# A change to a kernel

A Trainium2 kernel in raw Bass. Each change is traced through the code before it is run; then its result is given, and at the end why.

## The inputs

From the reference program:

~~~python
D_MODEL = 1024
BATCH = 1
SEQ = 512
DEPTH = 2
DEC_BATCH = 8
DEC_SEQ = 4
PAST_LEN = 2048
PAGE_SIZE = 128
N_MIXERS = 2
N_LRU_LAYERS = (DEPTH + 1) // 2
N_SWA_LAYERS = DEPTH // 2
D_RNN = D_MODEL
LRU_BLOCKS = 8
LRU_BLOCK = D_RNN // LRU_BLOCKS
CONV_W = 4
LRU_C = 8.0
N_HEADS = 16
HEAD_DIM = 64
N_KV_HEADS = 2
GROUP = N_HEADS // N_KV_HEADS
WINDOW = 128
BLK = WINDOW
QKV_DIM = (N_HEADS + 2 * N_KV_HEADS) * HEAD_DIM
D_FF = 4 * D_MODEL
ALPHA = (2.0 * DEPTH) ** 0.25
BETA = (8.0 * DEPTH) ** -0.25
LN_EPS = 1e-5
kernel_name = 'hybrid_rglru_swa_sink_decoder_step'
~~~

The reference program's inputs, by name, type and shape:

~~~text
x_prompt: float32 [1, 512, 1024]
x_sample: float32 [8, 4, 1024]
state_lru_h: float32 [1, 8, 1024]
state_lru_conv: float32 [1, 8, 3, 1024]
cache_swa_k: float32 [1, 8, 128, 2, 64]
cache_swa_v: float32 [1, 8, 128, 2, 64]
lru_w_x: float32 [1, 1024, 1024]
lru_b_x: float32 [1, 1024]
lru_w_y: float32 [1, 1024, 1024]
lru_b_y: float32 [1, 1024]
lru_conv_w: float32 [1, 4, 1024]
lru_conv_b: float32 [1, 1024]
lru_w_ga: float32 [1, 8, 128, 128]
lru_b_ga: float32 [1, 8, 128]
lru_w_gi: float32 [1, 8, 128, 128]
lru_b_gi: float32 [1, 8, 128]
lru_lam: float32 [1, 1024]
lru_w_out: float32 [1, 1024, 1024]
lru_b_out: float32 [1, 1024]
swa_w_qkv: float32 [1, 1024, 1280]
swa_b_qkv: float32 [1, 1280]
swa_sinks: float32 [1, 16]
swa_w_o: float32 [1, 1024, 1024]
swa_b_o: float32 [1, 1024]
mlp_w_up: float32 [2, 1024, 4096]
mlp_w_down: float32 [2, 4096, 1024]
ln1_g: float32 [2, 1024]
ln1_b: float32 [2, 1024]
ln2_g: float32 [2, 1024]
ln2_b: float32 [2, 1024]
~~~

## The kernel

This version passes the check below. Parts that the changes do not touch are left out, as marked.

~~~python
import numpy as np
import concourse.bass as bass
from concourse import mybir
from contextlib import ExitStack
F32 = mybir.dt.float32
F32R = mybir.dt.float32r
ALU = mybir.AluOpType
ACT = mybir.ActivationFunctionType
AX = mybir.AxisListType
D = 1024
SEQ, DEC_B, DEC_T = 512, 8, 4
NS = DEC_B * DEC_T
TOK = SEQ + NS
KT = D // 128
# ... lines 15 to 23 left out
HALF = [(0, 256), (256, TOK - 256)]
HW = TOK - 256
# ... lines 26 to 70 left out
def build(nc, xp_t, xs_t, vec, w_y, w_x, w_ga, w_gi, w_out, w_qkv, w_o, w_up, w_down,
          ck_t, cache_k, cache_v, y_t, small, k_p, v_p, k_s, v_s):
    ctx = ExitStack()
    with ctx:
# ... lines 75 to 99 left out
        dv = place("dv", [128, 12, KT], F32)
# ... lines 101 to 118 left out
        rstd = place("rstd", [128, HW], F32, t_at["th_r"] + 4 * HW)
        msq = place("msq", [128, HW], F32, t_at["decay"])
# ... lines 121 to 138 left out
        def hidden_places(l):
# ... lines 140 to 146 left out
            return {k: tuple(place(f"part_{l}_{k}_{part}", [128, 2, HIDDEN_WIDTH[k]], F32R, a)
# ... lines 148 to 152 left out
        vc = place("vc", [128, DEC_B, WIN], F32, t_at["m_hi"] + m_half + 4096)
        v_t = place("v_t", [128, TOK], F32, t_at["m_lo"] + m_half)
        k_t = place("k_t", [128, TOK], F32, t_at["m_lo"] + m_half + 4 * TOK)
        v_tok = place("v_tok", [128, NB, 128], F32, t_at["m_lo"] + m_half + 8 * TOK)
        k_tok = place("k_tok", [128, 128], F32, t_at["m_lo"] + m_half + 8 * TOK + 2048)
        kv_new = place("kv_new", [NS, 2, 128], F32, t_at["m_lo"] + m_half + 8 * TOK + 2560)
        q_a = place("q_a", [128, 4, SEQ], F32, t_at["m_hi"])
        q_b = place("q_b", [128, 4, SEQ], F32, t_at["m_lo"])
        probs = place("probs", [128, PROBS, 4, SPAN], F32, t_at["sq"])
        sqt_late = place("sqt_late", [128, 2, HW], F32, t_at["z"] + 8 * HW)
        probs_t = place("probs_t", [128, 2, 2, 512], F32, t_at["gate_hi"])
        stat = place("stat", [128, 4, 8, 4], F32, t_at["xc_lo"])
        rows16 = place("rows16", [128, 2, 2, HD], F32, t_at["xc_lo"] + 512)
        fin = place("fin", [96, 12], F32, t_at["u"])
        diag = place("diag", [96, 3, 96], F32, t_at["u"] + 64)
        q_s = place("q_s", [128, DEC_B, KT, DEC_T], F32, t_at["xc_hi"])
        assert t_at["sq"] + PROBS * 16 * SPAN <= nc.sbuf_usable_end
        def q_tile(i):
            return (q_a if i < 4 else q_b)[:, i % 4, :]
        bank = ctx.enter_context(nc.psum_tensor("bank", [128, BANKS, 512], F32))
        def sem(name):
            return ctx.enter_context(nc.semaphore(name))
        s_vec = sem("vec_loaded")
        s_xa = [sem(f"x_half_a_loaded_{k}") for k in range(4)]
        s_xb = sem("x_half_b_loaded")
        s_arrived = [sem(f"slab_arrived_{i}") for i in range(STAGES)]
        s_whi, s_wlo = sem("slab_hi_done"), sem("slab_lo_done")
        s_unit = sem("unit_done")
        s_evA, s_evV = sem("read_by_scalar"), sem("read_by_vector")
        s_xhi, s_xlo, s_res0 = sem("x_hi_done"), sem("x_lo_done"), sem("residual_ready")
        s_const = sem("constants_ready")
        s_sp, s_spe = sem("softplus_in"), sem("softplus_exp")
        s_dv = sem("derived_ready")
        s_halo, s_conv = sem("halo_ready"), sem("conv_done")
        s_xchi, s_xclo = sem("xc_hi_done"), sem("xc_lo_done")
        s_root, s_gated = sem("root_ready"), sem("gated_ready")
        s_scan, s_p = sem("scan_done"), sem("product_ready")
        s_phi, s_plo = sem("product_hi_done"), sem("product_lo_done")
# ... lines 191 to 197 stand in the diff
        s_xu, s_xd = sem("up_chain_base_arrived"), sem("down_chain_base_arrived")
        s_yin, s_zin = sem("corner_block_arrived"), sem("side_block_arrived")
        s_base, s_first = sem("first_chunk_base_arrived"), sem("first_chunk_added")
        s_ux, s_dx = sem("up_chain_added"), sem("down_chain_added")
        s_uy, s_dy = sem("up_corner_added"), sem("down_corner_added")
        s_up, s_dn = sem("up_product_tile_done"), sem("down_product_pair_done")
        s_keep, s_comb = sem("product_kept"), sem("product_combined")
        s_relu, s_sqd = sem("hidden_rectified"), sem("hidden_squared")
        s_ghi, s_glo, s_gsum = sem("part_hi_done"), sem("part_lo_done"), sem("part_sum_ready")
        s_acc = sem("down_pair_added")
        s_ssum = sem("token_sum_ready")
        s_scaled = sem("residual_scaled")
        s_shi, s_slo = sem("token_sum_hi_done"), sem("token_sum_lo_done")
        s_cache = sem("cache_loaded")
        s_tok = sem("token_major_transposed")
        s_tokc = sem("token_major_copied")
        s_sc, s_sm, s_max = sem("scores_done"), sem("scores_masked"), sem("max_ready")
        s_exp, s_den, s_nrm = sem("exp_done"), sem("denominators_ready"), sem("probs_normed")
        s_pt, s_pt_read = sem("probs_transposed"), sem("probs_t_copied")
# ... lines 217 to 223 stand in the diff
        block = ctx.enter_context(nc.Block())
        def turned(l, b):
            return (b + mark[("first", l)] - 4) % BANKS
        def before(l, c):
            return (CHUNKS - 2) * l + c - 1
        def turn_of(l, c):
            return 2 * l + (c > 0)
        def V(name, a=0, n=1):
            at = VEC[name][0]
            return vecs[:, at + a:at + a + n]
        reader = []
        mark = {}
        special = {}
        def plan(name, who, banks=()):
            mark[name] = len(reader)
            for k, b in enumerate(banks):
                special[len(reader) + k] = b
            reader.extend(who)
        def bank_of(n):
            return special[n] if n in special else n % BANKS
        def used_before(n):
            return max(k for k in range(n) if bank_of(k) == bank_of(n))
        for s in range(8):
            plan(("x", s), "AA")
            if s:
                plan(("gate", s - 1), "AAAA")
            plan(("y", s), "AA")
        plan(("gate", 7), "AAAA")
        def ahead(L):
            return 2 if L == 0 else 1
        def plan_tiles(name, L, banks=()):
            plan((name, L, 0), "V" * 8, banks)
            plan((name, L, 1, 0), "V" * ahead(L))
            plan(("ln", L, 0), "AV")
            plan((name, L, 1, 1), "V" * (8 - ahead(L)))
        def plan_mlp(l):
            plan(("ln", 2 * l, 1), "AV")
            plan(("first", l), "A" * 4 + "V" * 8 + "A" * 4 + "V" * 8)
# ... lines 262 to 490 left out
        def _(sp):
# ... lines 492 to 615 left out
        def _(act):
            A = nc.scalar.activation
            seq = [0]
            def ordered(ins):
                seq[0] += 1
                ins.then_inc(s_seqA, 1)
                return seq[0]
            def split(js):
                for j in js:
                    hi, _, raw = split_targets(j)
# ... lines 626 to 664 left out
            def chain_gates(s):
                p, (_, n) = s // 2, HALF[s % 2]
# ... lines 667 to 669 left out
                for t in range(2):
                    m = 2 * p + t
                    A(th_r[:, t, :n], unit(m0 + 2 * t)[:, :n], ACT.Tanh, bias=dv[:, 0, m:m + 1], scale=0.5)\
                        .then_inc(s_evA, 1)
                    A(th_g[:, t, :n], unit(m0 + 2 * t + 1)[:, :n], ACT.Tanh, bias=dv[:, 1, m:m + 1], scale=0.5)\
                        .then_inc(s_evA, 1)
                act.wait_ge(s_evA, read_by(m0 + 4, "A"))
            def chain_decay(s):
                p, (_, n) = s // 2, HALF[s % 2]
                for t in range(2):
                    m = 2 * p + t
                    last = ordered(A(decay[:, t, :n], th_r[:, t, :n], ACT.Exp, bias=dv[:, 2, m:m + 1],
                                     scale=dv[:, 2, m:m + 1]))
                act.wait_ge(s_seqA, last)
                for t in range(2):
                    m = 2 * p + t
                    last = ordered(A(th_r[:, t, :n], th_r[:, t, :n], ACT.Tanh, bias=dv[:, 3, m:m + 1],
                                     scale=dv[:, 3, m:m + 1]))
                return last
            def chain_root(s, last):
                _, n = HALF[s % 2]
                act.wait_ge(s_seqA, last)
                A(th_r[:, :, :n], th_r[:, :, :n], ACT.Sqrt).then_inc(s_root, 1)
# ... lines 693 to 696 left out
            def copy_u(s, t):
# ... lines 698 to 700 left out
                if h == 1:
                    ordered(A(us[:, t, :, 3:], src[:, 256:n].rearrange("p (b t) -> p b t", t=DEC_T),
                              ACT.Identity, bias=V("b_x", 2 * p + t)))
                A(u[:, t, 3:3 + 256], src[:, 0:256], ACT.Identity, bias=V("b_x", 2 * p + t)).then_inc(s_evA, 1)
            def gelu(s, t):
                p, (_, n) = s // 2, HALF[s % 2]
# ... lines 707 to 711 left out
            for s in range(8):
                h, (_, n) = s % 2, HALF[s % 2]
# ... lines 714 to 739 left out
                act.wait_ge(s_conv, s + 1)
                if s >= 1:
                    act.wait_ge(s_unit, mark[("gate", s - 1)] + 4)
                A(xc_hi[:, :, :n], xc[s % 2][:, :, :n], ACT.Copy).then_inc(s_xchi, 1)
                if s == 7:
                    break
                if s >= 2:
                    act.wait_ge(s_plo, s - 1)
                if s >= 1:
                    chain_root(s - 1, last)
                gelu(s, 0)
                gelu(s, 1)
                split(next_jobs(s)[1 + h:])
            split(next_jobs(7)[1:])
            chain_hi(6)
            o1 = job_at[("o", 0, 1)][0]
            split([o1])
            chain_gates(7)
            split(range(o1 + 1, o1 + 4))
            last = chain_decay(7)
            def square(L, h, m):
                c0, n = HALF[h]
                pos = tile_pos(L, h, m)
                act.wait_ge(s_evV, read_by(unit_of("down" if L % 2 else "o", L, h, m) + 1, "V"))
                if pos >= 2:
                    act.wait_ge(s_s2, pos - 1)
                A((sqt_late if L == 2 else sqt)[:, pos % 2, :n], acc[:, m, c0:c0 + n], ACT.Square).then_inc(s_sqt, 1)
            square(0, 0, 0)
            square(0, 0, 1)
            chain_root(7, last)
            act.wait_ge(s_evA, read_by(mark[("y", 7)] + 2, "A"))
            A(z[:, 1, :, :HW], z[:, 1, :, :HW], ACT.Gelu_apprx_tanh).then_inc(s_gelu, 1)
            square(0, 0, 2)
            square(0, 0, 3)
            chain_hi(7)
            def norm_stats(L, h):
                _, n = HALF[h]
                m0 = mark[("ln", L, h)]
                idx = 2 * L + h
# ... lines 779 to 786 stand in the diff
                act.wait_ge((s_s1, s_s2)[part], tile_pos(L, h, 7) + 1)
                if no >= 2:
                    act.wait_ge(s_unit, mark[("ln", *SPLIT_SUMS[no // 2 - 1])] + part + 1)
                    act.wait_ge(s_redlo, no - 1)
                A(red_hi[:, part, :n], sums[h][part][:, :n], ACT.Copy).then_inc(s_redhi, 1)
            def norm_apply(L, h, beside=lambda t: None):
                c0, n = HALF[h]
                idx = 2 * L + h
                for k in range(KT):
                    act.wait_ge(s_xhat, 4 * idx + k // 2 + 1)
                    g, b = V("ln_g", L * KT + k), V("ln_b", L * KT + k)
                    xhat = acc[:, k, c0:c0 + n]
                    if L < 3:
                        A(x_hi[:, k, c0:c0 + n], xhat, ACT.Identity, bias=b, scale=g)
                        A(xhat, xhat, ACT.Identity, bias=b, scale=g).then_inc(s_y, 1)
                    elif k % 2 == 0:
                        A(xhat, xhat, ACT.Identity, bias=b, scale=g).then_inc(s_yout[0], 1)
                    if k % 2:
                        beside(k // 2)
            def tiles(L, early, late):
                def beside(t):
                    if t:
                        square(L, 1, 2 + t)
                        split(late[t - 1:t])
                for m in range(4 if L == 0 else KT, KT):
                    split(early[m:m + 1])
                    square(L, 0, m)
                if L == 2:
                    sum_hi(L, 0, 0)
                    sum_hi(L, 0, 1)
                for m in range(ahead(L)):
                    square(L, 1, m)
                norm_stats(L, 0)
                for m in range(ahead(L), 3):
                    square(L, 1, m)
                norm_apply(L, 0, beside)
                square(L, 1, 6)
                square(L, 1, 7)
                split(late[3:])
# ... lines 826 to 972 left out
            def qkv(g, h, ts=range(4)):
                c0, n = HALF[h]
                for t in ts:
# ... lines 976 to 980 left out
                    else:
                        bq = dv[:, 4, i - 2:i - 1]
                        if h == 1:
                            ordered(A(q_s[:, :, i - 2, :], src[:, 256:n].rearrange("p (b t) -> p b t", t=DEC_T),
# ... lines 985 to 1002 left out
            def take_transposes(o):
# ... lines 1004 to 1007 left out
                if step_width(TILES[o]) > WIN:
                    ordered(ins)
# ... lines 1010 to 1020 left out
            exponentials(1)
            qkv(1, 1, [0])
            exponentials(2)
            qkv(1, 1, [1])
            take_transposes(0)
            oj = job_at[("o", 1, 0)][0]
            split([oj])
            qkv(2, 0, [0])
            take_transposes(1)
            exponentials(3)
            act.wait_ge(s_tok, 1)
            A(v_tok[:, :, :], bank[:, FILL[0], :].rearrange("p (n d) -> p n d", n=NB), ACT.Copy).then_inc(s_tokc, 1)
            act.wait_ge(s_tok, 2)
            A(k_tok[:, :], bank[:, FILL[1], 0:128], ACT.Copy).then_inc(s_tokc, 1)
            A(kv_new[:, :, :], bank[0:NS, FILL[1], 128:384].rearrange("p (n d) -> p n d", n=2), ACT.Copy)\
                .then_inc(s_tokc, 1)
            qkv(2, 0, [1])
            split([oj + 1])
            take_mixed(0)
            for o in range(2, 17):
                take_transposes(o)
                if w_o_slab(o) is not None:
                    split([w_o_slab(o)])
                if o + 2 < 17:
                    exponentials(o + 2)
                if o in (2, 3):
                    qkv(1, 1, [o])
                elif o in (5, 6):
                    qkv(2, 1, [o - 5])
                if o == DEC:
                    act.wait_ge(s_rows, 1)
                    A(rows16[:, :, :, :], bank[:, PV[o % 2], 0:256].rearrange("p (v b d) -> p v b d", v=2, b=2),
                      ACT.Copy).then_inc(s_rowsc, 1)
                for v in mixed_now(o):
                    take_mixed(v)
                if late_now(o) is not None:
                    square(2, 0, late_now(o))
            tiles(2, (), next_slabs(("mlp", 1)))
# ... lines 1059 to 1066 stand in the diff
                A(a, a, ACT.Identity, bias=V("ln_b", 3 * KT + k), scale=V("ln_g", 3 * KT + k)).then_inc(s_yout[0], 1)
        @block.vector
        def _(dve):
            vt = nc.vector
            seq = [0]
            def ordered(ins):
                seq[0] += 1
                ins.then_inc(s_seqV, 1)
                dve.wait_ge(s_seqV, seq[0])
            def split(js):
                for j in js:
                    hi, lo, raw = split_targets(j)
                    dve.wait_ge(s_whi, j + 1)
                    vt.tensor_tensor(lo, raw, hi.bitcast(F32), ALU.subtract).then_inc(s_wlo, 1)
            def split_in(l, c, k, i=0):
                s = slot_of(l, k)
                dve.wait_ge(s_whi, i * SPLITS + (round_at[(l, c, k)] + 1))
                vt.tensor_tensor(w_lo[:, s, :], raw_of(l, c, k), w_hi[:, s, :].bitcast(F32), ALU.subtract)\
                    .then_inc(s_wlo, 1)
            def slab_in(l, k):
                st, s = up_slab_at[l][k][0], (job_at[("chunk", l, CHUNKS - 1)][1] + k) % SLOTS
                dve.wait_ge(s_whi, round_at[(l, CHUNKS - 1, k)] + 1)
                vt.tensor_tensor(w_lo[:, s, :], stage[:, st, :], w_hi[:, s, :].bitcast(F32), ALU.subtract)\
                    .then_inc(s_wlo, 1)
            def halves(k):
                return x_hi[:, k:k + 4, 0:256].bitcast(F32), x_lo[:, k:k + 4, 0:256].bitcast(F32)
            def token_sums_12(l):
                hi, lo = halves(0)
                dve.wait_ge(s_y, 8 * (4 * l + 1) + 8)
                vt.tensor_tensor(raw_a[:, :, :], acc[:, 0:4, 256:TOK], acc[:, 4:8, 256:TOK], ALU.subtract).then_inc(s_ssum, 1)
                dve.wait_ge(s_ssum, 4 * l + 1)
                seq[0] += 1
                vt.tensor_copy(raw_b[:, :, 256:HW], raw_a[:, :, 256:HW]).then_inc(s_seqV, 1)
                ordered(vt.tensor_tensor(raw_b[:, :, 0:256], raw_a[:, :, 0:256], hi, ALU.subtract))
                vt.tensor_tensor(raw_b[:, :, 0:256], raw_b[:, :, 0:256], lo, ALU.subtract).then_inc(s_ssum, 1)
            def token_sum_3(l, part):
                hi, lo = halves(0)
                if part == 0:
                    dve.wait_ge(s_slo, 4 * l + 1)
                    seq[0] += 2
                    vt.tensor_scalar(raw_a[:, :, 256:HW], acc[:, 0:4, 512:TOK], -1.0, None, ALU.mult)\
                        .then_inc(s_seqV, 1)
                    vt.tensor_tensor(raw_a[:, :, 0:256], hi, acc[:, 0:4, 256:512], ALU.subtract).then_inc(s_seqV, 1)
                else:
                    dve.wait_ge(s_seqV, seq[0])
                    vt.tensor_tensor(raw_a[:, :, 0:256], raw_a[:, :, 0:256], lo, ALU.add).then_inc(s_ssum, 1)
            def token_sum_4(l):
                hi, lo = halves(4)
                dve.wait_ge(s_slo, 4 * l + 2)
                ordered(vt.tensor_tensor(raw_b[:, :, 0:256], hi, raw_b[:, :, 0:256], ALU.add))
# ... lines 1117 to 1138 left out
            def derive_in():
                lam = V("lam", 0, KT)
                ordered(vt.tensor_scalar(tiny[:, 0, :], lam, -1.0, None, ALU.mult))
                vt.tensor_tensor(tiny[:, 1, :], tiny[:, 0, :], lam, ALU.max).then_inc(s_sp, 1)
                vt.tensor_scalar(dv[:, 0, :], V("b_ga", 0, KT), 0.5, None, ALU.mult)
                vt.tensor_scalar(dv[:, 1, :], V("b_gi", 0, KT), 0.5, None, ALU.mult)
                vt.tensor_scalar(dv[:, 4, :], V("b_qkv", 2, KT), HD ** -0.5, None, ALU.mult)
            e, zz, z2, f = (tiny[:, k, :] for k in (2, 3, 4, 5))
            def derive_series():
                dve.wait_ge(s_spe, 1)
                ordered(vt.tensor_scalar(zz, e, 2.0, None, ALU.add))
                ordered(vt.reciprocal(z2, zz))
                ordered(vt.tensor_tensor(zz, e, z2, ALU.mult))
                ordered(vt.tensor_tensor(z2, zz, zz, ALU.mult))
                ordered(vt.tensor_scalar(f, z2, 1.0 / 15.0, None, ALU.mult))
                ordered(vt.scalar_tensor_tensor(f, f, 1.0 / 13, z2, ALU.add, ALU.mult))
            def derive():
                for k in (11, 9, 7, 5, 3):
                    ordered(vt.scalar_tensor_tensor(f, f, 1.0 / k, z2, ALU.add, ALU.mult))
                ordered(vt.scalar_tensor_tensor(f, f, 1.0, zz, ALU.add, ALU.mult))
                ordered(vt.tensor_scalar(f, f, 2.0, None, ALU.mult))
                ordered(vt.tensor_scalar(tiny[:, 0, :], tiny[:, 0, :], 0.0, None, ALU.max))
                ordered(vt.tensor_tensor(f, f, tiny[:, 0, :], ALU.add))
                ordered(vt.tensor_scalar(dv[:, 3, :], f, 2.0, None, ALU.mult))
                vt.tensor_scalar(dv[:, 2, :], f, -4.0, None, ALU.mult).then_inc(s_dv, 1)
            def halo(s):
# ... lines 1165 to 1169 left out
                else:
                    at = VEC["conv_state"][0] + 2 * p * DEC_B * 3
                    state = vecs[:, at:at + 2 * DEC_B * 3].rearrange("p (t b k) -> p t b k", t=2, b=DEC_B)
                    for t in range(2):
                        seq[0] += 1
                        vt.tensor_copy(us[:, t, :, 0:3], state[:, t]).then_inc(s_seqV, 1)
                    vt.tensor_copy(u[:, :, 0:3], u[:, :, 256:259]).then_inc(s_halo, 1)
            def gated(s):
                _, n = HALF[s % 2]
# ... lines 1179 to 1181 left out
            def recur(s):
# ... lines 1183 to 1186 left out
                ordered(vt.scalar_tensor_tensor(th_r[:, :, :n], decay[:, :, :n], 1.0, th_r[:, :, :n],
                                                ALU.add, ALU.mult))
                ordered(vt.scalar_tensor_tensor(th_g[:, :, :n], th_r[:, :, :n], 0.5, th_g[:, :, :n],
                                                ALU.mult, ALU.mult))
                if h == 1:
# ... lines 1192 to 1194 left out
                    ordered(vt.tensor_tensor(t3, decay[:, :, first], h0, ALU.mult))
                    ordered(vt.tensor_tensor(th_g[:, :, first], th_g[:, :, first], t3, ALU.add))
                    ordered(vt.memset(decay[:, :, first], 0.0))
# ... lines 1198 to 1204 left out
                for t in range(2):
                    m = 2 * p + t
                    seq[0] += 1
                    vt.tensor_copy(out_small[:, m, 0:1], th_r[:, t, 255:256]).then_inc(s_seqV, 1)
                    if h == 1:
                        seq[0] += 1
                        vt.tensor_copy(out_small[:, m, 1:9], th_r[:, t, 256 + DEC_T - 1:n:DEC_T]).then_inc(s_seqV, 1)
# ... lines 1212 to 1232 left out
            for s in range(8):
# ... lines 1234 to 1243 left out
                for k in range(CONV):
                    for t in range(2):
# ... lines 1246 to 1250 left out
                        else:
                            ins = vt.scalar_tensor_tensor(xp, u[:, t, k:k + 256], wk, xp, ALU.mult, ALU.add)
                        if h == 1:
                            seq[0] += 1
                            ins.then_inc(s_seqV, 1)
# ... lines 1256 to 1258 left out
                            else:
                                ins = vt.scalar_tensor_tensor(xs, us[:, t, :, k:k + DEC_T], wk, xs, ALU.mult, ALU.add)
                        if k == CONV - 1 and t == 1:
                            ins.then_inc(s_conv, 1)
                        else:
                            seq[0] += 1
                            ins.then_inc(s_seqV, 1)
                    if k < CONV - 1:
                        dve.wait_ge(s_seqV, seq[0])
                if h == 1:
                    for t in range(2):
                        m = 2 * p + t
                        rows = out_small[:, m, 9:36].rearrange("p (b k) -> p b k", k=3)
                        seq[0] += 2
                        vt.tensor_copy(rows[:, 0, :], u[:, t, 256:259]).then_inc(s_seqV, 1)
                        vt.tensor_copy(rows[:, 1:9, :], us[:, t, :, DEC_T:DEC_T + 3]).then_inc(s_seqV, 1)
# ... lines 1275 to 1295 left out
            def tile_done(L, h, m, src, n_read):
# ... lines 1297 to 1301 left out
                pos = tile_pos(L, h, m)
# ... lines 1303 to 1305 left out
                if pos:
                    dve.wait_ge(s_s1, pos)
                s1 = sums[h][0]
                if m == 0:
                    vt.tensor_copy(s1[:, :n], acc[:, m, c0:c0 + n]).then_inc(s_s1, 1)
                else:
                    vt.tensor_tensor(s1[:, :n], acc[:, m, c0:c0 + n], s1[:, :n], ALU.add).then_inc(s_s1, 1)
            def norm_stats(L, h):
                _, n = HALF[h]
                m0 = mark[("ln", L, h)]
                idx = 2 * L + h
                dve.wait_ge(s_evA, read_by(m0 + 1, "A"))
                ordered(vt.tensor_tensor(msq[:, :n], mean[:, :n], mean[:, :n], ALU.mult))
                vt.tensor_tensor(msq[:, :n], unit(m0 + 1)[:, :n], msq[:, :n], ALU.subtract).then_inc(s_evV, 1)
                dve.wait_ge(s_evV, read_by(m0 + 2, "V"))
                vt.tensor_scalar(msq[:, :n], msq[:, :n], 0.0, EPS, ALU.max, ALU.add).then_inc(s_var, 1)
            def sum_lo(L, h, part):
                _, n = HALF[h]
                no = sum_no(L, h, part)
                dve.wait_ge(s_redhi, no + 1)
                if no >= 2:
                    dve.wait_ge(s_unit, mark[("ln", *SPLIT_SUMS[no // 2 - 1])] + part + 1)
                vt.tensor_tensor(red_lo[:, part, :n], sums[h][part][:, :n], red_hi[:, part, :n].bitcast(F32),
                                 ALU.subtract).then_inc(s_redlo, 1)
            def norm_apply(L, h, after_low=lambda t: None, after_mult=lambda t: None, after_centre=lambda: None,
                           after_root=lambda: None):
                c0, n = HALF[h]
                idx = 2 * L + h
                def pair(a, t):
                    return a[:, 2 * t:2 * t + 2, c0:c0 + n]
                def wide(a):
                    return a[:, 0:n].rearrange("p (o n) -> p o n", o=1).broadcast_to([128, 2, n])
                def low(t):
                    if L == 3:
                        return
                    dve.wait_ge(s_y, 8 * idx + 2 * t + 2)
                    vt.tensor_tensor(pair(x_lo, t), pair(acc, t), pair(x_hi, t).bitcast(F32), ALU.subtract)\
                        .then_inc(s_ylo, 2)
                for t in range(4):
                    seq[0] += 1
# ... lines 1346 to 1352 stand in the diff
                    after_mult(t)
                for t in range(4):
                    low(t)
                    after_low(t)
            def add_tile(name, L, h, m):
                n0 = unit_of(name, L, h, m)
                tile_done(L, h, m, unit(n0), read_by(n0 + 1, "V"))
            def tiles(name, L, early, late):
                def beside(t):
                    add_tile(name, L, 1, 3 + t)
                    if t:
                        split(late[t - 1:t])
                for m in range(4 if L == 0 else KT, KT):
                    add_tile(name, L, 0, m)
                    if m % 2:
                        split(early[m // 2:m // 2 + 1])
                if L == 2:
                    dve.wait_ge(s_pt, 17)
                    sum_lo(L, 0, 0)
                    sum_lo(L, 0, 1)
                for m in range(ahead(L)):
                    add_tile(name, L, 1, m)
                norm_stats(L, 0)
                norm_apply(L, 0, beside, after_centre=lambda: [add_tile(name, L, 1, m) for m in range(ahead(L), 2)],
                           after_root=lambda: add_tile(name, L, 1, 2))
                add_tile(name, L, 1, 7)
                split(late[3:])
            def up(l, q, c=0):
                c0, n = HALF[q // 4]
                n0 = up_unit(l, c, q // 4, q % 4)
                t0 = turn_of(l, c) * 8 + q
                dve.wait_ge(s_evA, read_by(n0 + 1, "A"))
                dve.wait_ge(s_hlo, t0 + 1)
                vt.tensor_tensor(h_sq[:, q % 2, :n], relu[:, q % 2, :n], relu[:, q % 2, :n], ALU.mult)\
                    .then_inc(s_hsq, 1)
                dve.wait_ge(s_hhi, t0 + 1)
                dve.wait_ge(s_hsq, t0 + 3)
                vt.tensor_tensor(m_lo[:, q % 4, c0:c0 + n], h_sq[:, q % 2, :n],
# ... lines 1391 to 1496 left out
            def mlp(l):
# ... lines 1498 to 1522 left out
                ordered(vt.memset(h11[:, :, 256:HW], 0.0))
# ... lines 1524 to 1584 left out
            def mask_max(o):
# ... lines 1586 to 1591 left out
                seq[0] += 1
                vt.tensor_copy(probs[:, o % PROBS, :, w:w + 1], sink.rearrange("p (e c) -> p e c", c=1))\
                    .then_inc(s_seqV, 1)
# ... lines 1595 to 1597 left out
                if T < 16:
                    mk = V("mask", 2 * WIN - w, w).rearrange("p (o c) -> p o c", o=1).broadcast_to([128, 4, w])
                    vt.tensor_tensor(pr, src, mk, ALU.add).then_inc(s_sm, 1)
                else:
                    mk = V("mask_rows", 0, 2 * w).rearrange("p (b c) -> p b c", b=2)
                    for v in range(2):
                        ins = vt.tensor_tensor(pr[:, 2 * v:2 * v + 2, :], src[:, 2 * v:2 * v + 2, :], mk, ALU.add)
                        if v == 0:
                            seq[0] += 1
                            ins.then_inc(s_seqV, 1)
                    ins.then_inc(s_sm, 1)
                dve.wait_ge(s_sm, o + 1)
                dve.wait_ge(s_seqV, seq[0])
# ... lines 1611 to 1614 left out
            def denominators(o):
                st = stat[:, o % 4]
                dve.wait_ge(s_exp, 4 * o + 4)
                vt.reciprocal(st[:, 6, :], st[:, 2, :]).then_inc(s_den, 1)
            def mixed_lo(o):
                dve.wait_ge(s_ohi, o + 1)
                dst, src = mixed(o, x_lo)
                hi, _ = mixed(o, x_hi)
# ... lines 1623 to 1627 left out
            mask_max(2)
            denominators(1)
            mask_max(3)
            denominators(2)
            mask_max(4)
            denominators(3)
            mixed_lo(0)
            for o in range(2, 17):
                if o + 3 < 17:
                    mask_max(o + 3)
                if o == DEC - 3:
                    for v in mixed_now(o - 1):
                        mixed_lo(v)
                if late_now(o) is not None:
                    dve.wait_ge(s_res, 16)
                    add_tile("o", 2, 0, late_now(o))
                if o == DEC - 4:
                    continue
                if o + 2 < 17:
                    denominators(o + 2)
                for v in mixed_now(o):
                    mixed_lo(v)
            dve.wait_ge(s_wlo, job_at[("o", 1, 0)][0] + 8)
            tiles("o", 2, (), next_slabs(("mlp", 1)))
            mlp(1)
            def columns(t):
                return acc[:, 2 * t:2 * t + 2, 256:TOK]
            def spread(b):
                return bank[:, b, 0:HW].rearrange("p (o n) -> p o n", o=1).broadcast_to([128, 2, HW])
            def centre(t):
                dve.wait_ge(s_sqt, tile_pos(3, 1, 2 * t + 1) + 1)
                seq[0] += 1
                vt.tensor_tensor(columns(t), columns(t), spread(mean_bank), ALU.subtract).then_inc(s_seqV, 1)
            dve.wait_ge(s_fin, 1)
            centre(0)
            centre(1)
            dve.wait_ge(s_fin, 3)
            dve.wait_ge(s_finsq, 1)
# ... lines 1666 to 1672 stand in the diff
                .then_inc(s_diag, 1)
            centre(2)
            centre(3)
            dve.wait_ge(s_seqV, seq[0])
            dve.wait_ge(s_finroot, 1)
            for t in range(4):
                vt.scalar_tensor_tensor(columns(t), columns(t), float(D), spread(root_bank), ALU.mult, ALU.mult)\
                    .then_inc(s_xhat, 1)
            for k in (5, 7):
                dve.wait_ge(s_xhat, 4 * 7 + k // 2 + 1)
                a = acc[:, k, 256:TOK]
                vt.tensor_scalar(a, a, V("ln_g", 3 * KT + k), V("ln_b", 3 * KT + k), ALU.mult, ALU.add)\
                  .then_inc(s_yfin, 1)
        @block.gpsimd
# ... lines 1687 to 1693 stand in the diff
                    pool.wait_ge(s_xlo, 4 * h + k // 2 + 1)
                    pt.tensor_scalar(acc[:, k, c0:c0 + n], acc[:, k, c0:c0 + n], ALPHA, V("b_out", k),
                                     ALU.mult, ALU.add).then_inc(s_res0, 1)
            residual0(0, range(6))
            def low_product(s):
                p, (c0, n) = s // 2, HALF[s % 2]
                pool.wait_ge(s_phi, s + 1)
                pt.tensor_tensor(m_lo[:, 2 * p:2 * p + 2, c0:c0 + n], z[:, s % 2, :, :n],
                                 m_hi[:, 2 * p:2 * p + 2, c0:c0 + n].bitcast(F32), ALU.subtract).then_inc(s_plo, 1)
            pool.wait_ge(s_xchi, 2)
            residual0(0, range(6, 8))
            for s in range(2, 6):
                pool.wait_ge(s_xchi, s + 1)
                residual0(1, range(2 * s - 4, 2 * s - 2))
            def add_square(L, h, m):
                _, n = HALF[h]
                pos = tile_pos(L, h, m)
                s2 = sums[h][1]
                squares = sqt_late if L == 2 else sqt
                pool.wait_ge(s_sqt, pos + 1)
                if pos:
                    pool.wait_ge(s_s2, pos)
                if m == 0:
# ... lines 1717 to 1722 stand in the diff
                for k in range(KT):
                    a = acc[:, k, c0:c0 + n]
                    if L == 1:
                        pool.wait_ge(s_ylo, 8 * 3 + (k + 1 if h else 2))
                        pt.tensor_scalar(a, a, ALPHA, V("b_o", k), ALU.mult, ALU.add).then_inc(s_res, 1)
                    elif k % 2:
                        pool.wait_ge(s_xhat, 4 * idx + k // 2 + 1)
                        pt.tensor_scalar(a, a, V("ln_g", L * KT + k), V("ln_b", L * KT + k), ALU.mult, ALU.add)\
                          .then_inc(s_yout[1], 1)
            def tiles(L):
                for pos in range(KT if L else 0, 2 * KT):
# ... lines 1734 to 1739 stand in the diff
                pool.wait_ge(*after)
                added(raw_of(l, c, k), up_block(l, c, row, col), on)
            def down_sum(l, c, k, row, col, on, after):
                pool.wait_ge(*after)
                added(raw_of(l, c, k), down_block(l, c, row, col), on)
            def all_sums(l):
                up_sum(l, 1, UT1, 0, 1, s_ux, (s_xu, 16 * (6 * l + 1)))
                up_sum(l, 1, UT2, 0, 1, s_first, (s_base, 16 * (l + 1)))
                up_sum(l, 1, UT2, 1, 1, s_first, (s_first, 48 * l + 16))
                up_sum(l, 1, UT3, 0, 1, s_uy, split_done(l, 1, U22))
                for c in range(1, CHUNKS - 1):
                    up_sum(l, c, UT4, 1, 0, s_first if c == 1 else s_ux, split_done(l, c, UT2))
                    down_sum(l, c, DT1, 0, 1, s_dx, split_done(l, c, D11))
                    down_sum(l, c, DT2, 1, 1, s_dx, split_done(l, c, DT1))
                    down_sum(l, c, DT3, 0, 1, s_dy, split_done(l, c, D22))
                    if c < CHUNKS - 2:
                        up_sum(l, c + 1, UT1, 0, 1, s_ux, split_done(l, c + 1, U11))
                    down_sum(l, c, DT4, 1, 0, s_dx, split_done(l, c, DT2))
                    if c < CHUNKS - 2:
                        up_sum(l, c + 1, UT2, 1, 1, s_ux, split_done(l, c + 1, UT1))
                    if c < CHUNKS - 2:
                        up_sum(l, c + 1, UT3, 0, 1, s_uy, split_done(l, c + 1, U22))
            def mlp(l):
                L = 2 * l + 1
                if l:
# ... lines 1765 to 1781 stand in the diff
            all_sums(0)
            pool.wait_ge(s_wlo, slabs_of(0, CHUNKS - 1) + 8)
            pool.wait_ge(*up_done(0, CHUNKS - 2, 6, 1))
            pool.dma_start(kc_t[:, :, :], ck_t).then_inc(s_cache, 16)
            pool.dma_start(vc[:, :, :], cache_v.rearrange("b s c -> s b c")).then_inc(s_cache, 16)
            pool.dma_start(k_s[:, 0:WIN - DEC_T, :], cache_k[:, DEC_T:WIN, :]).then_inc(s_kept, 16)
            pool.dma_start(v_s[:, 0:WIN - DEC_T, :], cache_v[:, DEC_T:WIN, :]).then_inc(s_kept, 16)
            pool.dma_start(small, out_small[:, :, :]).then_inc(s_kept, 16)
            mlp(0)
            def normalise(o):
                w = step_width(TILES[o])
                pool.wait_ge(s_den, o + 1)
                for e in range(4):
                    pr = probs[:, o % PROBS, e, 0:w]
                    pt.tensor_scalar(pr, pr, stat[:, o % 4, 6, e:e + 1], 1.0, ALU.mult, ALU.mult).then_inc(s_nrm, 1)
            def slab_lo(j):
                hi, lo, raw = split_targets(j)
                pool.wait_ge(s_whi, j + 1)
                pool.wait_ge(s_wlo, j)
                pt.tensor_tensor(lo, raw, hi.bitcast(F32), ALU.subtract).then_inc(s_wlo, 1)
            oj = job_at[("o", 1, 0)][0]
            normalise(0)
            normalise(1)
            slab_lo(oj)
            normalise(2)
            normalise(3)
            slab_lo(oj + 1)
            for o in range(2, 17):
                if w_o_slab(o) is not None:
                    slab_lo(w_o_slab(o))
                if late_now(o - 1) is not None:
                    add_square(2, 0, late_now(o - 1))
# ... lines 1814 to 1819 stand in the diff
        def _(pe):
            mm = nc.tensor.matmul
            def free_bank(n):
                if n >= BANKS:
                    prev = used_before(n)
                    who = reader[prev]
                    pe.wait_ge(s_evA if who == "A" else s_evV, read_by(prev + 1, who))
            def product(n, width, pieces, gate={}):
                out = bank[:, bank_of(n), :width]
                last = len(pieces) - 1
                for k, (wh, wl, xh, xl) in enumerate(pieces):
                    if k in gate:
                        pe.wait_ge(*gate[k])
                    mm(out, wh, xh, start=(k == 0), stop=False)
                    mm(out, wh, xl, start=False, stop=False)
                    ins = mm(out, wl, xh, start=False, stop=(k == last))
                ins.then_inc(s_unit, 1)
            def slab(w0, k, off):
                s = (w0 + k) % SLOTS
                return w_hi[:, s, off:off + 128], w_lo[:, s, off:off + 128]
            def act_cols(hi, lo, k, h):
                c0, n = HALF[h]
                return hi[:, k, c0:c0 + n], lo[:, k, c0:c0 + n]
            def pair_unit(n, w0, t, h):
                free_bank(n)
                product(n, HALF[h][1], [(*slab(w0, k // 4, 256 * (k % 4) + 128 * t), *act_cols(x_hi, x_lo, k, h))
                                        for k in range(KT)])
            def quad_pieces(w0, t, h, hi=x_hi, lo=x_lo):
                return [(*slab(w0, k // 2, 512 * (k % 2) + 128 * t), *act_cols(hi, lo, k, h)) for k in range(KT)]
            def down_pieces(w0, m, h):
                return [(*slab(w0, k, 128 * m), *act_cols(m_hi, m_lo, k, h)) for k in range(4)]
            def gates(s):
                p, h = s // 2, s % 2
                n = HALF[h][1]
                pe.wait_ge(s_wlo, job_at[("gates", p)][0] + 1)
                pe.wait_ge(s_xclo, s + 1)
                for t in range(2):
                    for g in range(2):
                        n0 = mark[("gate", s)] + 2 * t + g
# ... lines 1859 to 1862 left out
            def norm_sums(L, h):
                _, n = HALF[h]
# ... lines 1865 to 1926 left out
            for _ in range(WARM):
# ... lines 1928 to 2119 left out
            def mlp(l):
                j0, w0 = job_at[("mlp", l)]
                idx = 4 * l
                last = CHUNKS - 1
                group_by_half(up_unit(l, 0, 0, 0), 0, lambda t: quad_pieces(w0, t, 0),
                              lambda k: ((s_wlo, j0 + k // 2 + 1), (s_ylo, 8 * idx + k + 1)),
                              lambda: norm_sums(2 * l, 1), *((1, 3) if l else (2, 1)))
                down(l, 0, 0, w0)
                group_by_half(up_unit(l, 0, 1, 0), 1, lambda t: quad_pieces(w0, t, 1),
                              lambda k: ((s_ylo, 8 * (idx + 1) + k + 1),))
# ... lines 2130 to 2296 left out
            pe.wait_ge(s_diag, 1)
            for b in range(3):
                ins = mm(bank[:, root_bank, 96 * b:96 * b + 96], ones[0:96, :], diag[:, b, :], start=True, stop=True)
            ins.then_inc(s_finroot, 1)
def kernel(x_prompt, x_sample, state_lru_h, state_lru_conv, cache_swa_k, cache_swa_v,
# ... lines 2302 to 2331 left out
    parts = {
# ... lines 2333 to 2339 left out
        "sinks": np.broadcast_to(sinks.reshape(NKV, GRP // 2, 2).transpose(1, 0, 2).reshape(1, 16), (128, 16)),
# ... lines 2341 to 2380 left out
~~~

## The check

Each version is built for the chip and then run in the instruction-level simulator with its race detector on. The run must end, and the outputs must be finite and agree with the reference within bounds. A version can fail by a data race, a semaphore race, a deadlock, NaN or inf, wrong values, a read of memory that it has not written, or a refusal by the build. The simulator fills memory that was never written with NaN and refuses most reads of bytes that still belong to an earlier tile.

## Change 1, to the kernel above

~~~diff
--- before.py
+++ after.py
@@ -191,7 +191,7 @@
         s_gelu = sem("last_gelu_done")
         s_sqt, s_s1, s_s2 = sem("square_ready"), sem("sum_added"), sem("square_added")
         s_redhi, s_redlo, s_ones = sem("sum_hi_done"), sem("sum_lo_done"), sem("ones_rounded")
-        s_var, s_std = sem("variance_ready"), sem("deviation_ready")
+        s_var, s_std = sem("variance_ready"), sem("inverse_root_ready")
         s_xhat, s_y, s_ylo, s_res = sem("normed"), sem("y_ready"), sem("y_lo_done"), sem("residual_done")
         s_yout = [sem("y_out_even"), sem("y_out_odd")]
         s_hhi, s_hsq, s_hlo = sem("hidden_hi"), sem("hidden_sq"), sem("hidden_lo")
@@ -217,7 +217,7 @@
         s_pv, s_ohi, s_olo = sem("values_done"), sem("mixed_hi"), sem("mixed_lo")
         s_rows, s_rowsc = sem("decode_rows_done"), sem("decode_rows_copied")
         s_fin, s_finsq, s_finvar = sem("final_sums_done"), sem("final_mean_squared"), sem("final_variance_ready")
-        s_finstd, s_diag, s_finroot = sem("final_deviation_ready"), sem("diagonal_ready"), sem("final_root_spread")
+        s_finstd, s_diag, s_finroot = sem("final_inverse_root_ready"), sem("diagonal_ready"), sem("final_root_spread")
         s_yfin = sem("y_out_vector")
         s_out, s_kept, s_kv_kept = sem("trunk_written"), sem("states_written"), sem("new_keys_values_written")
         s_seqA, s_seqV, s_seqP = sem("scalar_order"), sem("vector_order"), sem("pool_order")
@@ -779,8 +779,6 @@
                 if idx:
                     act.wait_ge(s_xhat, 4 * idx)
                 A(mean[:, :n], unit(m0)[:, :n], ACT.Copy).then_inc(s_evA, 1)
-                act.wait_ge(s_var, idx + 1)
-                A(rstd[:, :n], msq[:, :n], ACT.Sqrt).then_inc(s_std, 1)
             def sum_hi(L, h, part):
                 _, n = HALF[h]
                 no = sum_no(L, h, part)
@@ -1059,8 +1057,6 @@
             mlp(1)
             act.wait_ge(s_fin, 2)
             A(fin[:, 0:3], bank[0:96, column_bank, 0:3], ACT.Square).then_inc(s_finsq, 1)
-            act.wait_ge(s_finvar, 1)
-            A(fin[:, 4:7], fin[:, 4:7], ACT.Sqrt).then_inc(s_finstd, 1)
             for k in range(0, KT, 2):
                 act.wait_ge(s_xhat, 4 * 7 + k // 2 + 1)
                 a = acc[:, k, 256:TOK]
@@ -1346,7 +1342,6 @@
                     vt.tensor_tensor(pair(acc, t), pair(acc, t), wide(mean), ALU.subtract).then_inc(s_seqV, 1)
                 after_centre()
                 dve.wait_ge(s_std, idx + 1)
-                ordered(vt.reciprocal(rstd[:, :n], rstd[:, :n]))
                 after_root()
                 for t in range(4):
                     vt.tensor_tensor(pair(acc, t), pair(acc, t), wide(rstd), ALU.mult).then_inc(s_xhat, 1)
@@ -1666,7 +1661,6 @@
             ordered(vt.tensor_tensor(fin[:, 4:7], bank[0:96, square_bank, 0:3], fin[:, 0:3], ALU.subtract))
             vt.tensor_scalar(fin[:, 4:7], fin[:, 4:7], 0.0, EPS, ALU.max, ALU.add).then_inc(s_finvar, 1)
             dve.wait_ge(s_finstd, 1)
-            ordered(vt.reciprocal(fin[:, 8:11], fin[:, 4:7]))
             vt.tensor_tensor(diag[:, :, :], V("ident", 0, 96)[0:96, :].rearrange("p (o n) -> p o n", o=1)
                              .broadcast_to([96, 3, 96]),
                              fin[:, 8:11].rearrange("p (b o) -> p b o", o=1).broadcast_to([96, 3, 96]), ALU.mult)\
@@ -1687,7 +1681,10 @@
         def _(pool):
             pt = nc.gpsimd
             seq = [0]
+            exponent = dv[:, 5, :]
+            pt.memset(exponent[:, 0:1], -0.5).then_inc(s_seqP, 1)
             pool.wait_ge(s_vec, 16)
+            pool.wait_ge(s_seqP, 1)
             def residual0(h, ks=range(KT)):
                 c0, n = HALF[h]
                 for k in ks:
@@ -1717,6 +1714,13 @@
                     pt.tensor_copy(s2[:, :n], squares[:, pos % 2, :n]).then_inc(s_s2, 1)
                 else:
                     pt.tensor_tensor(s2[:, :n], squares[:, pos % 2, :n], s2[:, :n], ALU.add).then_inc(s_s2, 1)
+            def inverse_root(L, h):
+                _, n = HALF[h]
+                idx = 2 * L + h
+                pool.wait_ge(s_var, idx + 1)
+                if idx:
+                    pool.wait_ge(s_xhat, 4 * idx)
+                pt.tensor_tensor(rstd[:, :n], msq[:, :n], exponent[:, 0:1].broadcast_to([128, n]), ALU.pow).then_inc(s_std, 1)
             def residual(L, h):
                 c0, n = HALF[h]
                 idx = 2 * L + h
@@ -1734,6 +1738,8 @@
                     if (L, pos) == (0, 4):
                         low_product(7)
                     add_square(L, pos // KT, pos % KT)
+                    if pos % KT == KT - 1:
+                        inverse_root(L, pos // KT)
             def added(dst, src, done):
                 pt.dma_start(dst, src, accum_op=ALU.add).then_inc(done, 16)
             def up_sum(l, c, k, row, col, on, after):
@@ -1765,17 +1771,21 @@
                     all_sums(l)
                 for m in range(KT):
                     add_square(L, 0, m)
+                inverse_root(L, 0)
                 if l:
                     residual(L, 0)
                 for m in range(KT - l):
                     add_square(L, 1, m)
                 if l:
+                    pool.wait_ge(s_finvar, 1)
+                    pt.tensor_tensor(fin[:, 8:11], fin[:, 4:7], exponent[0:96, 0:1].broadcast_to([96, 3]), ALU.pow).then_inc(s_finstd, 1)
                     for k in (1, 3):
                         pool.wait_ge(s_xhat, 4 * 7 + k // 2 + 1)
                         a = acc[:, k, 256:TOK]
                         pt.tensor_scalar(a, a, V("ln_g", 3 * KT + k), V("ln_b", 3 * KT + k), ALU.mult, ALU.add)\
                           .then_inc(s_yout[1], 1)
                     return
+                inverse_root(L, 1)
                 residual(L, 0)
                 residual(L, 1)
             tiles(0)
@@ -1814,6 +1824,7 @@
                 if o + 2 < 17:
                     normalise(o + 2)
             add_square(2, 0, late_now(16))
+            inverse_root(2, 0)
             tiles(2)
             mlp(1)
         @block.tensor
~~~

### Trace

1. The diff, hunk by hunk.
   - The labels of `s_std` and `s_finstd` change. Only strings.
   - Scalar `norm_stats` loses its wait on `s_var` and the Sqrt `msq` → `rstd` that raised `s_std`.
   - Scalar's end loses the wait on `s_finvar` and the Sqrt of `fin[:, 4:7]` that raised `s_finstd`.
   - Vector `norm_apply` loses `ordered(vt.reciprocal(rstd...))`: `rstd`, one `s_seqV` increment and one `s_seqV` wait.
   - Vector's end loses `ordered(vt.reciprocal(fin[:, 8:11], ...))`.
   - Pool gains a memset of `dv[:, 5, 0:1]` to -0.5, with `s_seqP` raised and awaited.
   - Pool gains `inverse_root(L, h)`: `msq`, exponent → `rstd`, raising `s_std`.
   - Pool calls it in `tiles`, in `mlp`, and once before `tiles(2)`. It also gains a pow into `fin[:, 8:11]` that raises `s_finstd`.

2. Exponent. Is it written before it is read? The memset raises `s_seqP` to 1 and `pool.wait_ge(s_seqP, 1)` follows, before any pow. `dv` is [128, 12, 8], so row 5 is in bounds. Printed users take rows 0 to 4, the last with columns `i - 2`. Whether a left-out line uses row 5 cannot be seen. The Pool section is printed throughout and has no other `s_seqP` increment, so the value 1 is unambiguous there.

3. Operand legality. `msq`, `rstd`, `exponent` and `fin` are placed in SBUF, so no Pool operand is in PSUM. The broadcasts are [128, n] and [96, 3], matching the outputs. All are F32 and start at partition 0. The Trainium skill does not say whether Pool takes `ALU.pow`. The input is at least EPS after `ALU.max, ALU.add`, so the power -0.5 is finite.

4. Does `rstd` have its old contents protected? `inverse_root` waits `s_var >= idx + 1`, then `s_xhat >= 4 * idx`. For idx 0, Vector's `s_var` instruction follows its wait for Scalar's mean copy. For idx 1 the four multiplies of idx 0 must have raised `s_xhat` to 4. For idx 6 the value is 24. Scalar's own earlier use of the region precedes its mean copy. Where a later `norm_stats` overwrites `msq`, that comes after Vector has awaited `s_std`. These accesses are ordered.

5. Can Pool block the squares that the statistics need? In `tiles(0)`, inverse_root(0, 0) comes after pos 7, with `s_s2` at 8. Scalar does `square(0,1,0)` and `square(0,1,1)` before `norm_stats`; pos 9 needs `s_s2 >= 8`, which holds. Pos 10 needs 9, but it is issued after the mean copy. For L = 2, counted within the layer, only pos 8 precedes the mean and needs 7. At the end of `tiles`, inverse_root(L, 1) has all 16 squares behind it. For L = 3, the old `residual(3, 0)` already awaited `s_xhat` before the half 1 squares, so the new wait is no tighter. For L = 1, Scalar's order lies in left-out lines.

6. Final statistics. Pool does 7 squares of half 1, waits `s_finvar >= 1`, and writes `fin[:, 8:11]`. Vector raises `s_finvar`, then waits `s_finstd >= 1` before `diag`. The Vector centring of pairs 0 to 3 is followed by an explicit `dve.wait_ge(s_seqV, seq[0])` before the final multiplies. That wait survives, so the loss of the reciprocal costs nothing here.

7. `norm_apply` on Vector, the removed line. Before the change the sequence was: four subtractions `pair(acc, t) - wide(mean)`, each with `seq[0] += 1` and `.then_inc(s_seqV, 1)`; `after_centre()`; the wait on `s_std`; `ordered(reciprocal)`; `after_root()`; four multiplies into the same `pair(acc, t)`. `ordered` contains `dve.wait_ge(s_seqV, seq[0])`. If `seq[0]` is S before the loop, the subtractions bring it to S + 4. With no ordered work in `after_centre`, the reciprocal makes it S + 5 and Vector waits for S + 5. That wait covered all four subtractions as well as the reciprocal.

8. What now orders subtraction t before multiply t? Both touch `acc[:, 2t:2t+2, c0:c0+n]`: the multiply reads what the subtraction wrote and overwrites it. Only `dve.wait_ge(s_std, idx + 1)` stands between. `s_std` comes from Pool's pow, which depends on `s_var`, raised in Vector's `norm_stats` before the subtractions, and on the previous multiplies through `s_xhat`. Neither depends on the present subtractions, so `s_std` can be reached while they are in flight. The wait on it cannot carry their completion.

9. Does the Vector queue close this? The page "VectorE: DVE Perf Modes" in the Trainium skill says that the pipeline drain does not make a same-engine read after write safe, and names a semaphore as one thing that removes the stale read. An intervening instruction can hide the stale value, but it gives the detector no semaphore edge. The final section in step 6, with the same subtract and multiply pattern, awaits `s_seqV` explicitly.

10. Could the callbacks supply the wait? In `tiles`, `after_root` calls `add_tile(..., 2)`, and `tile_done` has a printed wait on `s_s1`; some of its lines are left out. For L = 0 the `s_s1` increments that this wait counts come from adds to `sums` issued before the subtractions. The defaults of `after_centre` and `after_root` do nothing; which calls in `mlp` use them is in left-out lines. For t = 0, idx 0, the pair is `acc[:, 0:2, 0:256]`; for t = 3 it is `acc[:, 6:8, 0:256]`. The low parts wait on `s_y` only after the multiplies, too late to help.

11. Weighing. The Pool waits form no printed cycle and the pow operands are initialised. The legality of pow and the hidden use of `dv` row 5 remain small risks. The clear fault is the lost `s_seqV` wait, which leaves the subtractions and multiplies on `acc` unordered in `norm_apply`, on every schedule. The detector should report it at an early norm, before any output is compared. The expected failure is a data race.

Verdict before the run: it fails with a data race (chance of passing: 12 in 100).

### Result

The version failed with a data race.

~~~text
RaceCondition: Single-core race (core 0)
READ(acc_56) without proper synchronization with prior op WRITE(acc_56) which is DVE instruction #734, but this READ is only synchronized with DVE instructions through #733.
Prior Instruction I-3866 : DVE TensorTensor out=[dt.float32@acc_56_set+256:[[4352, 128], [544, 2], [1, 288]]] in=[dt.float32@acc_56_set+256:[[4352, 128], [544, 2], [1, 288]], dt.float32@mean_83_set:[[288, 128], [0, 2], [1, 288]]] op=AluOpType.subtract  update:S[vector_order]++1
Current Instruction I-3877 : DVE TensorTensor out=[dt.float32@acc_56_set+256:[[4352, 128], [544, 2], [1, 288]]] in=[dt.float32@acc_56_set+256:[[4352, 128], [544, 2], [1, 288]], dt.float32@rstd_84_set:[[288, 128], [0, 2], [1, 288]]] op=AluOpType.mult  update:S[normed]++1
Prior Instruction Traceback:
  File
~~~

## Trying a fix

Step 8 found this. DVE instruction #734, I-3866, is the subtraction for `t = 0` with `c0 = 256`, `n = 288`, raising `vector_order`; I-3877 is its multiply, synchronised only through #733. The multiplies need an `s_seqV` wait after `after_centre()`; the final section keeps its own.

~~~diff
--- before.py
+++ after.py
@@ -1343,4 +1343,5 @@
                 after_centre()
                 dve.wait_ge(s_std, idx + 1)
+                dve.wait_ge(s_seqV, seq[0])
                 after_root()
                 for t in range(4):
~~~

The wait counts all four subtractions before any multiply is issued, in both halves of every norm. Each counted increment belongs to an earlier Vector instruction, so it adds no cycle, and it needs no space. What remains is what the first fault may have hidden: the place of Pool's `inverse_root(1, 0)` among squares ordered by left-out Scalar lines, left-out users of `dv` row 5, and the final pow. A pass is the likelier result. Chance of passing: 77 in 100.

The patched version passed the check.

The run confirms that the restored wait closes the race and that nothing behind it fails the check; the patched version was not run on a chip. The patch cures the fault, keeps Pool's pow and puts a wait back at the point where the first kernel had one. The forecast's "in both halves of every norm" is too wide: half 1 of the last norm runs through `centre`, outside `norm_apply`, and has its own wait.

## Why change 1 failed

The deciding rule is the detector's, and the VectorE page agrees that the pipeline drain does not stand in for it: on Vector, a read after a write on the same engine needs a wait that covers the write, or an explicit drain. The message says "through #733", so a wait that counts a later DVE instruction would cover #734 as well. Before the change, the `dve.wait_ge(s_seqV, seq[0])` inside `ordered(vt.reciprocal(...))` supplied it. Harm on a chip is not run and unclear: that page measured that one intervening DVE op also removes the stale read, and at least three subtractions lie between the reported pair.

The trace in hindsight. The forecast was right. Steps 7 and 8 decided it. Step 11 was too wide in saying that the pairs are unordered in `norm_apply` without exception: half 0 of the first layer is normed before any half 1, and the message names half 1. The word "Only" in step 8 is too wide for the same half, since the `after_root` callback, which step 10 takes up, stands there too and contains a wait. Step 10 rested partly on left-out lines of `tile_done` and `mlp`. The `add_tile` call in `after_root` probably supplied a wait that covered half 0, but some lines of `tile_done` are not printed. The patched version keeps the Pool pow and the use of `dv` row 5, so those two doubts are settled for the build and the simulator only.

To carry over. When a change moves an operation to another engine and deletes an `ordered(...)` call, list every earlier increment that its embedded wait covered, and check that the new semaphore's chain, or another wait that remains, covers each of those instructions before its result is used.
